# Rescheduling of the mixer phase: convolution tap buffer, late convolution tiles, stream row turns and the start of attention

A Trainium2 kernel in raw Bass, reviewed for correctness before it was run.

## The reference

~~~python
import jax, jax.numpy as jnp
from jax import lax
import numpy as np
D_MODEL = 1024
BATCH = 1
SEQ = 512
DEPTH = 2
DEC_BATCH = 8
DEC_SEQ = 16
PAST_LEN = 256
CHUNK = 64
N_HEADS = 8
HEAD_DIM = 64
ATT_W = N_HEADS * HEAD_DIM
IDX_HEADS = 4
IDX_DIM = 64
TOPK_MAX = 256
CONV_W = 512
CONV_K = 3
D_FF = 2816
Q_BLOCK = 64
ROPE_THETA = 10000.0
EPS = 1e-6
NEG = -1e30
IDX_SCALE = (IDX_DIM ** -0.5) * (IDX_HEADS ** -0.5)
IN_SIZES = (ATT_W, ATT_W, ATT_W, IDX_HEADS * IDX_DIM, IDX_DIM, IDX_HEADS, CONV_W, CONV_W, CONV_W, 2 * D_MODEL)
W_IN_COLS = sum(IN_SIZES)
kernel_name = 'dsa_shortconv_macaron_stream_step'
def rms_norm(x, g):
    xf = x.astype(jnp.float32)
    y = xf * lax.rsqrt(jnp.mean(xf * xf, axis=-1, keepdims=True) + EPS)
    return (y * g.astype(jnp.float32)).astype(x.dtype)
def half_swiglu(x, g, w_up, w_down):
    h = rms_norm(x, g)
    a, b = jnp.split(h @ w_up, 2, axis=-1)
    return x + 0.5 * ((jax.nn.silu(a) * b) @ w_down)
def rope(x, pos):
    half = x.shape[-1] // 2
    freqs = ROPE_THETA ** (-jnp.arange(half, dtype=jnp.float32) / half)
    ang = pos.astype(jnp.float32)[:, None] * freqs[None, :]
    cos = jnp.cos(ang)[:, None, :]
    sin = jnp.sin(ang)[:, None, :]
    xf = x.astype(jnp.float32)
    x1, x2 = xf[..., :half], xf[..., half:]
    return jnp.concatenate([x1 * cos - x2 * sin, x1 * sin + x2 * cos], axis=-1).astype(x.dtype)
def dsa_attend(q, qi, wi, k_all, v_all, ki_all, q_pos, k_pos, top_k):
    B = q.shape[0]
    s_idx = jnp.einsum('bthd,bsd->bths', qi, ki_all).astype(jnp.float32)
    score = jnp.einsum('bths,bth->bts', jax.nn.relu(s_idx), wi.astype(jnp.float32)) * IDX_SCALE
    q_chunk = q_pos // CHUNK
    k_chunk = k_pos // CHUNK
    adm = k_chunk[None, :] <= q_chunk[:, None]
    score = jnp.where(adm[None], score, NEG)
    _, idx = lax.top_k(score, top_k)
    valid = k_chunk[idx] <= q_chunk[None, :, None]
    bidx = jnp.arange(B)[:, None, None]
    k_sel = k_all[bidx, idx]
    v_sel = v_all[bidx, idx]
    logits = jnp.einsum('bthd,btkhd->bhtk', q, k_sel).astype(jnp.float32) * (HEAD_DIM ** -0.5)
    logits = jnp.where(valid[:, None], logits, NEG)
    p = jax.nn.softmax(logits, axis=-1).astype(v_sel.dtype)
    return jnp.einsum('bhtk,btkhd->bthd', p, v_sel)
def sparse_attention(q, qi, wi, k_all, v_all, ki_all, q_pos, k_pos, top_k):
    B, T = q.shape[0], q.shape[1]
    if T <= Q_BLOCK:
        return dsa_attend(q, qi, wi, k_all, v_all, ki_all, q_pos, k_pos, top_k)
    nb = T // Q_BLOCK
    def blk(a):
        return jnp.moveaxis(a.reshape((B, nb, Q_BLOCK) + a.shape[2:]), 1, 0)
    xs = (blk(q), blk(qi), blk(wi), q_pos.reshape(nb, Q_BLOCK))
    out = lax.map(lambda s: dsa_attend(s[0], s[1], s[2], k_all, v_all, ki_all, s[3], k_pos, top_k), xs)
    return jnp.moveaxis(out, 0, 1).reshape(B, T, N_HEADS, HEAD_DIM)
def split_cols(p):
    offs = []
    acc = 0
    for s in IN_SIZES[:-1]:
        acc += s
        offs.append(acc)
    return jnp.split(p, offs, axis=-1)
def layer(x, pos, k_past, v_past, ki_past, conv_past,
          ffn1_norm, ffn1_up, ffn1_down, mix_norm, w_in, conv_w, w_branch, w_out,
          ffn2_norm, ffn2_up, ffn2_down):
    B, T, _ = x.shape
    x = half_swiglu(x, ffn1_norm, ffn1_up, ffn1_down)
    h = rms_norm(x, mix_norm)
    q, k, v, qi, ki, wi, cb, cc, cx, gates = split_cols(h @ w_in)
    q = rope(q.reshape(B, T, N_HEADS, HEAD_DIM), pos)
    k = rope(k.reshape(B, T, N_HEADS, HEAD_DIM), pos)
    v = v.reshape(B, T, N_HEADS, HEAD_DIM)
    qi = rope(qi.reshape(B, T, IDX_HEADS, IDX_DIM), pos)
    ki = rope(ki[:, :, None, :], pos)[:, :, 0, :]
    u = cc * cx
    if k_past is None:
        k_all, v_all, ki_all = k, v, ki
        k_pos = pos
        conv_prev = jnp.zeros((B, CONV_K - 1, CONV_W), u.dtype)
    else:
        k_all = jnp.concatenate([k_past, k], axis=1)
        v_all = jnp.concatenate([v_past, v], axis=1)
        ki_all = jnp.concatenate([ki_past, ki], axis=1)
        k_pos = jnp.arange(k_all.shape[1])
        conv_prev = conv_past
    top_k = min(TOPK_MAX, k_all.shape[1] // 4)
    o_att = sparse_attention(q, qi, wi, k_all, v_all, ki_all, pos, k_pos, top_k).reshape(B, T, ATT_W)
    u_pad = jnp.concatenate([conv_prev, u], axis=1)
    y_conv = conv_w[0] * u_pad[:, 0:T]
    for j in range(1, CONV_K):
        y_conv = y_conv + conv_w[j] * u_pad[:, j:j + T]
    o_conv = cb * y_conv
    y_a = o_att @ w_branch[:ATT_W]
    y_b = o_conv @ w_branch[ATT_W:]
    g_a, g_b = jnp.split(jax.nn.sigmoid(gates), 2, axis=-1)
    x = x + (g_a * y_a + g_b * y_b) @ w_out
    x = half_swiglu(x, ffn2_norm, ffn2_up, ffn2_down)
    return x, k, v, ki, u_pad[:, -(CONV_K - 1):]
def setup_inputs(seed: int = 0) -> dict:
    key = jax.random.key(seed)
    ks = jax.random.split(key, 20)
    f = jnp.float32
    def w(k, shape, fan_in):
        return jax.random.normal(k, shape, f) * (fan_in ** -0.5)
    def gain(k, shape):
        return 1.0 + 0.01 * jax.random.normal(k, shape, f)
    return {
        'x_prompt': jax.random.normal(ks[0], (BATCH, SEQ, D_MODEL), f),
        'x_sample': jax.random.normal(ks[1], (DEC_BATCH, DEC_SEQ, D_MODEL), f),
        'cache_k': jax.random.normal(ks[2], (DEPTH, DEC_BATCH, PAST_LEN, N_HEADS, HEAD_DIM), f),
        'cache_v': jax.random.normal(ks[3], (DEPTH, DEC_BATCH, PAST_LEN, N_HEADS, HEAD_DIM), f),
        'cache_kidx': jax.random.normal(ks[4], (DEPTH, DEC_BATCH, PAST_LEN, IDX_DIM), f),
        'state_conv': jax.random.normal(ks[5], (DEPTH, DEC_BATCH, CONV_K - 1, CONV_W), f),
        'ffn1_norm': gain(ks[6], (DEPTH, D_MODEL)),
        'ffn1_up': w(ks[7], (DEPTH, D_MODEL, 2 * D_FF), D_MODEL),
        'ffn1_down': w(ks[8], (DEPTH, D_FF, D_MODEL), D_FF),
        'mix_norm': gain(ks[9], (DEPTH, D_MODEL)),
        'w_in': w(ks[10], (DEPTH, D_MODEL, W_IN_COLS), D_MODEL),
        'conv_w': w(ks[11], (DEPTH, CONV_K, CONV_W), CONV_K),
        'w_branch': w(ks[12], (DEPTH, ATT_W + CONV_W, D_MODEL), ATT_W),
        'w_out': w(ks[13], (DEPTH, D_MODEL, D_MODEL), D_MODEL),
        'ffn2_norm': gain(ks[14], (DEPTH, D_MODEL)),
        'ffn2_up': w(ks[15], (DEPTH, D_MODEL, 2 * D_FF), D_MODEL),
        'ffn2_down': w(ks[16], (DEPTH, D_FF, D_MODEL), D_FF),
        'final_norm': gain(ks[17], (D_MODEL,)),
    }
def reference(x_prompt, x_sample, cache_k, cache_v, cache_kidx, state_conv,
              ffn1_norm, ffn1_up, ffn1_down, mix_norm, w_in, conv_w, w_branch, w_out,
              ffn2_norm, ffn2_up, ffn2_down, final_norm):
    pos_p = jnp.arange(x_prompt.shape[1])
    pos_s = cache_k.shape[2] + jnp.arange(x_sample.shape[1])
    xp, xs = x_prompt, x_sample
    kp, vp, kip, cp = [], [], [], []
    kss, vss, kis, cs = [], [], [], []
    for i in range(DEPTH):
        wts = (ffn1_norm[i], ffn1_up[i], ffn1_down[i], mix_norm[i], w_in[i], conv_w[i],
               w_branch[i], w_out[i], ffn2_norm[i], ffn2_up[i], ffn2_down[i])
        xp, k1, v1, ki1, c1 = layer(xp, pos_p, None, None, None, None, *wts)
        xs, k2, v2, ki2, c2 = layer(xs, pos_s, cache_k[i], cache_v[i], cache_kidx[i], state_conv[i], *wts)
        kp.append(k1); vp.append(v1); kip.append(ki1); cp.append(c1)
        kss.append(k2); vss.append(v2); kis.append(ki2); cs.append(c2)
    y_prompt = rms_norm(xp, final_norm)
    y_sample = rms_norm(xs, final_norm)
    return (y_prompt, y_sample,
            jnp.stack(kp), jnp.stack(vp), jnp.stack(kip), jnp.stack(cp),
            jnp.stack(kss), jnp.stack(vss), jnp.stack(kis), jnp.stack(cs))
_drawn_inputs = setup_inputs
def setup_inputs(seed=0):
    import zlib
    import numpy as np
    out = dict(_drawn_inputs(seed))
    spreads = {}
    factors = {'ffn1_norm': 4.025,
     'ffn2_norm': 51.784,
     'final_norm': 188.797,
     'mix_norm': 3.648,
     'cache_k': 3.185,
     'cache_v': 4.357}
    for name, (base, spread) in spreads.items():
        noise = np.random.default_rng([zlib.crc32(name.encode()), seed]).standard_normal(out[name].shape)
        drawn = base * np.exp(spread * noise) if base else spread * noise
        out[name] = __import__('jax').numpy.asarray(drawn.astype(out[name].dtype))
    for name, factor in factors.items():
        out[name] = (out[name] * factor).astype(out[name].dtype)
    return out
~~~

## The kernel before

This version passed the check below.

Parts that the change does not touch are left out, as marked.

~~~python
from contextlib import ExitStack
import numpy as np
import concourse.bass as bass
from concourse import mybir
D_MODEL, SEQ, DEPTH, STREAMS, NEW, PAST = 1024, 512, 2, 8, 16, 256
HEADS, HD, ATT_W = 8, 64, 512
IDX_HEADS, CONV_W, D_FF = 4, 512, 2816
EPS = 1e-6
TOP_PROMPT = min(256, SEQ // 4)
TOP_STREAM = min(256, (PAST + NEW) // 4)
P = 128
T = SEQ + STREAMS * NEW
KEYS = PAST + NEW
HALF = T // 2
KB = D_MODEL // P
TT = T // P
FB = D_FF // P
GROUPS = [8, 7, 7]
AB = ATT_W // P
CB = CONV_W // P
FFN_TILES = 2 * FB + KB * len(GROUPS)
Q_AT, V_AT = 3, 3 + 2 * AB + 1
PROJ = V_AT + KB // 2 + 3 * CB
PROJ_RES = 3 + 2 * AB + 1 + 3 * CB
MIX_TILES = PROJ + 3 * KB + KB
FFN1_AT, MIX_AT, FFN2_AT = 0, FFN_TILES, FFN_TILES + MIX_TILES
GATE_AT = MIX_AT + PROJ
OUT_AT = GATE_AT + 3 * KB
TILES = 2 * FFN_TILES + MIX_TILES
MIX_RES, GATE_RES = FFN_TILES, FFN_TILES + PROJ_RES
OUT_RES, FFN2_RES = GATE_RES + 2 * KB, GATE_RES + 3 * KB
RESULTS = FFN2_RES + FFN_TILES
ALL_TILES = DEPTH * TILES
NEG = -1e30
TAKEN = -3.0e38
MASK = -float(2 ** 100)
IDX_UNITS = [(t, h) for t in (3, 2, 1) for h in range(IDX_HEADS)] + [(4, h) for h in range(IDX_HEADS)]
IDX_COLS = {1: 2 * P, 2: 3 * P, 3: 4 * P, 4: PAST + P}
SLOTS = IDX_COLS[4] + (-TOP_STREAM) % 8
ROUNDS = {1: TOP_PROMPT // 8, 2: TOP_PROMPT // 8, 3: TOP_PROMPT // 8, 4: (TOP_STREAM + 7) // 8}
NROUNDS = max(ROUNDS.values())
ATT_UNITS, ITEMS = [], []
# ... lines 43 to 48 left out
NU, NI, PAIRS = len(ATT_UNITS), len(ITEMS), HEADS // 2
ITEM_OF = [i for i, units in enumerate(ITEMS) for _ in units]
PROMPT_BEFORE = [sum(k == "prompt" for k, _, _ in ATT_UNITS[:u]) for u in range(NU)]
CONV_AT, CONV_RES = GATE_AT - 3 * CB, GATE_RES - 3 * CB
assert GATE_AT % 2 == TILES % 2 == RESULTS % 2 == MIX_AT % 2 == MIX_RES % 2 == CONV_AT % 2 == CONV_RES % 2 == 0
EARLY_CONV = 6
SPREAD_AFTER = 4
BEFORE_V = 5
LATE_CONV = 3 * CB - EARLY_CONV
PIECES = [[] for _ in range(NU + 3)]
# ... lines 59 to 61 left out
LATE_DONE = {_s: _t for _s in range(NU + 3) for _t, _c in PIECES[_s] if _c == KB - 1}
F = mybir.dt.float32
R = mybir.dt.float32r
B16 = mybir.dt.bfloat16
ALU = mybir.AluOpType
ACT = mybir.ActivationFunctionType
AX = mybir.AxisListType.X
def build(nc, wts, x_in, gains_in, cos_in, sin_in, ident_in, bmask_in, convw_in, state_in,
          kcache_in, vcache_in, kidx_in, y_out, k_out, v_out, ki_out, conv_out):
    ctx = ExitStack()
    with ctx:
# ... lines 73 to 121 left out
        wiT = at("wiT", [P, T], F, cache_at)
        scores = at("scores", [P, 9 * P], F, cache_at)
        s_scores = at("s_scores", [P, SLOTS], F, cache_at + 4 * 9 * P)
        ki_cache = at("ki_cache", [P, 4, PAST], F, cache_at + 4 * cache_words)
        qi_diag = at("qi_diag", [P, 2, P], F, cache_at + 4 * cache_words + 16 * PAST)
        assert 9 * P + SLOTS <= cache_words and 4 * PAST + 2 * P <= cache_words
        tmp, _ = new("tmp", [P, 3, T])
        prob, prob_at = new("prob", [P, 2, 4 * P])
        bmask_f = at("bmask_f", [P, P], F, prob_at)
        tap1 = at("tap1", [P, T], F, prob_at)
        prob3 = at("prob3", [P, 4 * P], F, mix_at + 10 * part)
        past = at("past", [P, CB + 1, STREAMS, 2], F, mix_at + 8 * part + 4096)
        probs = [prob[:, 0, :], prob[:, 1, :], prob3[:, :]]
        s_mask, _ = new("s_mask", [P, KEYS], B16)
        bmask, _ = new("bmask", [P, P], B16)
        ident, _ = new("ident", [P, P])
        ident_b, _ = new("ident_b", [P, P], B16)
        spread, _ = new("spread", [P, 2, HEADS, NEW], B16)
        ones, _ = new("ones", [P, 1])
# ... lines 141 to 144 left out
        tails, _ = new("tails", [P, CB, 2 + 2 * STREAMS])
        top8, _ = new("top8", [P, 4, 8])
        wi, _ = new("wi", [P, TT, IDX_HEADS])
        stats, _ = new("stats", [P, 3, TT])
        r_tok, _ = new("r_tok", [P, TT])
        neg_max, _ = new("neg_max", [P, 4])
        total, _ = new("total", [P, 4])
        inv, _ = new("inv", [P, 4])
        zero = total[:, 3:4]
        waited, _ = new("waited", [P, 4])
        lin = [ctx.enter_context(nc.psum_tensor(f"lin{i}", [P, 2, 512], F)) for i in range(2)]
        bank = ctx.enter_context(nc.psum_tensor("bank", [P, 4, 512], F))
        logit_banks = [bank[:, 0, :], bank[:, 1, :]]
        turn_banks = [bank[:, 2, :], lin[1][:, 1, :]]
        value_banks = [lin[1][:, 0, :]] + [bank[:, i, :] for i in range(4)]
        out_banks = [bank[:, 3, :], lin[1][:, 0, :]]
        def halves(ap):
            return ap.rearrange("p (a n) -> p a n", a=2)
        def res(slot):
            return lin[slot][:, :, 0:HALF]
        class Signal:
            def __init__(self, name, per_layer, ahead=0):
                self.sem = ctx.enter_context(nc.semaphore(name))
# ... lines 168 to 170 left out
        raw_in = [ctx.enter_context(nc.semaphore(f"raw_in{i}")) for i in range(2)]
        consts_in = ctx.enter_context(nc.semaphore("consts_in"))
        gains_landed = ctx.enter_context(nc.semaphore("gains_landed"))
        x_landed = [ctx.enter_context(nc.semaphore(f"x_landed{j}")) for j in range(KB)]
# ... lines 175 to 251 left out
        y_scaled = ctx.enter_context(nc.semaphore("y_scaled"))
        y_stored = ctx.enter_context(nc.semaphore("y_stored"))
        ident_in_place = ctx.enter_context(nc.semaphore("ident_in_place"))
        ones_set = ctx.enter_context(nc.semaphore("ones_set"))
        block = ctx.enter_context(nc.Block())
        NCONST = 2
# ... lines 258 to 273 left out
        def _(pool):
            def low(L, k, i=0, half=None):
                cols = slice(0, KB * P) if half is None else slice(half * KB * P // 2, (half + 1) * KB * P // 2)
                pool.wait_ge(hi_ready.sem, hi_ready.count(L, k + 1) + 2 * i)
# ... lines 278 to 288 left out
            def weigh_past(L, ct):
                st, sc, first = state[:, ct, :, :], past[:, ct, :, :], past[:, CB, :, 0:1]
                w = [convw[:, ct, i:i + 1].unsqueeze(2).to_broadcast([P, STREAMS, 2 - i]) for i in range(2)]
                if ct == 0:
                    pool.wait_ge(layer_in.sem, layer_in.count(L, 48))
                    pool.wait_ge(idx_products.sem, idx_products.count(L, len(IDX_UNITS)))
                else:
                    pool.wait_ge(conv_past.sem, conv_past.count(L, 4 * ct))
# ... lines 297 to 300 left out
            def convolve(L, ct):
                u0, u1, y = tmp[:, 1, :], tap1[:, :] if 3 * ct < EARLY_CONV else tmp[:, 0, :], tmp[:, 2, :]
                u0s, u1s, ys = [z[:, SEQ:T].rearrange("p (b t) -> p b t", t=NEW) for z in (u0, u1, y)]
                pool.wait_ge(conv_scaled.sem, conv_scaled.count(L, ct + 1))
                steps = [(y[:, 1:SEQ], u1[:, 0:SEQ - 1], 0), (ys[:, :, 1:NEW], u1s[:, :, 0:NEW - 1], 0),
                         (y[:, 2:SEQ], u0[:, 0:SEQ - 2], 1), (ys[:, :, 2:NEW], u0s[:, :, 0:NEW - 2], 2),
                         (ys[:, :, 0:2], past[:, ct, :, :], 4)]
                for out, src, after in steps:
                    if after:
                        pool.wait_ge(conv_step.sem, conv_step.count(L, 5 * ct + after))
                    if after == 4:
                        pool.wait_ge(conv_past.sem, conv_past.count(L, 4 * ct + 4))
                    nc.gpsimd.tensor_tensor(out, out, src, ALU.add).then_inc(conv_step.sem, 1)
            def gate_conv(L, ct):
                pool.wait_ge(conv_step.sem, conv_step.count(L, 5 * ct + 5))
                pool.wait_ge(evacuated.sem, evacuated.count(L, CONV_RES + 3 * ct + 3))
                nc.gpsimd.tensor_tensor(tmp[:, 2, :], tmp[:, 0, :], tmp[:, 2, :], ALU.mult).then_inc(conv_gated.sem, 1)
            with pool.Fori(0, DEPTH) as L:
                with pool.Fori(0, CONV_AT // 2) as i:
# ... lines 320 to 354 left out
        def _(pe):
            def passes(out, s, c, rhs_hi, rhs_lo, first, last):
# ... lines 357 to 361 left out
                return ins
            def linear(L, n, m, s, hi, lo, blocks=KB, before_last=None, out=None, after_block=None):
                out = res(s) if out is None else out
                pe.wait_ge(evacuated.sem, evacuated.count(L, m - 1))
# ... lines 366 to 412 left out
            def ffn(L, f, n0, m0):
                done = 0
                for nb in GROUPS:
# ... lines 416 to 424 left out
                    def last_hidden():
                        pe.wait_ge(g_ready.sem, g_ready.count(L, f * FB + done))
                    with pe.Fori(0, KB // 2) as i:
                        pe.wait_ge(g_ready.sem, g_ready.count(L, f * FB + done - 1))
                        for s in range(2):
                            linear(L, n0 + s + 2 * i, m0 + s + 2 * i, s, g_hi, g_lo, nb,
# ... lines 431 to 493 left out
            def weigh(L, item):
# ... lines 495 to 519 left out
                ins.then_inc(pv_done.sem, 1)
            def turn_rows(L, u):
                b = ATT_UNITS[u][1]
                pe.wait_ge(o_rows_out.sem, o_rows_out.count(L, b + 1))
# ... lines 524 to 526 left out
            with pe.Fori(0, DEPTH) as L:
# ... lines 528 to 530 left out
                units = iter(range(len(IDX_UNITS)))
                def proj(after_block=None):
                    nonlocal n, m
                    linear(L, n, m, n % 2, h_hi, h_lo, out=res(m % 2), after_block=after_block)
# ... lines 535 to 563 left out
                for _ in range(1 + AB):
                    proj()
                pe.wait_ge(relu_done.sem, relu_done.count(L, len(IDX_UNITS)))
                pe.wait_ge(evacuated.sem, evacuated.count(L, m - 1))
                for j in range(KB // 2):
                    value_tile(L, j)
                n, m = n + KB // 2, m + 1
                for _ in range(EARLY_CONV):
                    proj()
                pe.wait_ge(ident_in_place, 1)
                pe.wait_ge(masks_ready.sem, masks_ready.count(L, 1))
                pe.wait_ge(evacuated.sem, evacuated.count(L, m))
                for step in range(NU + 3):
                    if step < NU and step in (ITEMS[ITEM_OF[step]][0],):
                        logits(L, step)
                    def piece(tile, c):
                        n, m = CONV_AT + EARLY_CONV + tile, CONV_RES + EARLY_CONV + tile
                        if c == 0:
                            pe.wait_ge(evacuated.sem, evacuated.count(L, m))
                            pe.wait_ge(lo_ready.sem, lo_ready.count(L, n + 1))
                        ins = passes(res(0), n % 2, c, h_hi[:, c, :], h_lo[:, c, :], c == 0, c == KB - 1)
                        if c == KB - 1:
                            ins.then_inc(tile_done.sem, 1)
                    new_tile = bool(PIECES[step]) and PIECES[step][0][1] == 0
                    for tile, c in PIECES[step] if not new_tile else []:
                        piece(tile, c)
                    if 0 <= step - 2 < NU:
                        turn(L, step - 2)
                    if 0 <= step - 3 < NU and step - 3 == ITEMS[ITEM_OF[step - 3]][-1]:
                        weigh(L, ITEM_OF[step - 3])
                    for tile, c in PIECES[step] if new_tile else []:
                        piece(tile, c)
                    if step >= 4 and ATT_UNITS[step - 4][0] == "stream":
                        turn_rows(L, step - 4)
                with pe.Fori(0, KB // 2) as jj:
                    pe.wait_ge(evacuated.sem, evacuated.count(L, GATE_RES))
                    for j2 in range(2):
                        for s in range(2):
                            if s:
                                pe.wait_ge(o_kept.sem, o_kept.count(L, NI))
                            pe.wait_ge(evacuated.sem, evacuated.count(L, GATE_RES - 1 + 2 * j2 + s + 4 * jj))
                            ring = (3 * j2 + s) % 2
                            pe.wait_ge(lo_ready.sem, lo_ready.count(L, GATE_AT + 1 + 3 * j2 + s + 6 * jj))
# ... lines 607 to 630 left out
        def _(act):
            def split(L, k, i=0, step=2):
                s = k % 2
                act.wait_ge(tile_done.sem, L * TILES + (k - 1) + (step * i))
                act.wait_ge(raw_in[s], L * (8 * TILES) + 16 * (k // 2 + 1) + (8 * step) * i)
                nc.scalar.activation(w_hi[:, s, :], w_raw[:, s, :], ACT.Copy).then_inc(hi_ready.sem, 1)
            def norm_block(L, p, j):
                nc.scalar.activation(h_hi[:, j, :], x[:, j, :], ACT.Copy,
                                     scale=gain[:, j:j + 1]).then_inc(h_hi_done.sem, 1)
                if j:
                    act.wait_ge(acc_done.sem, acc_done.count(L, (p - 1) * KB + j))
# ... lines 642 to 651 left out
            def ffn(L, f, n0, m0):
                done = 0
                for g, nb in enumerate(GROUPS):
                    with act.Fori(0, nb) as i:
                        split(L, n0 + 2, i)
                        act.wait_ge(evacuated.sem, evacuated.count(L, m0 + 1 + 2 * i))
                        nc.scalar.activation(tmp[:, 1, :], tmp[:, 0, :], ACT.Silu).then_inc(silu_done.sem, 1)
                        split(L, n0 + 3, i)
                        act.wait_ge(evacuated.sem, evacuated.count(L, m0 + 2 + 2 * i))
                        nc.scalar.activation(g_hi[:, i, :], tmp[:, 2, :], ACT.Copy).then_inc(g_hi_done.sem, 1)
                    n0, m0, done = n0 + 2 * nb, m0 + 2 * nb, done + nb
                    if g < len(GROUPS) - 1:
# ... lines 664 to 669 left out
            def relu(L, u):
                n = IDX_COLS[IDX_UNITS[u][0]]
                act.wait_ge(idx_products.sem, idx_products.count(L, u + 1))
                if u >= 2:
                    act.wait_ge(idx_added.sem, idx_added.count(L, u - 1))
                nc.scalar.activation(prob[:, u % 2, 0:n], bank[:, u % 4, 0:n], ACT.Relu).then_inc(relu_done.sem, 1)
            def qi_hi(L, c):
# ... lines 677 to 694 left out
            def place_q(L, b):
# ... lines 696 to 704 left out
                nc.scalar.activation(spread[:, b % 2, :, :],
                                     ident_b[:, NEW * b:NEW * (b + 1)].unsqueeze(1).to_broadcast([P, HEADS, NEW]),
                                     ACT.Copy).then_inc(q_placed.sem, 1)
            def exps(L, u):
                p_ = probs[u % 3][:, 0:unit_columns(u)]
# ... lines 710 to 712 left out
            def take_turned(L, u):
                kind, a, h = ATT_UNITS[u]
                nb, item = blocks_of(u), ITEM_OF[u]
                src = turn_banks[u % 2][:, 0:nb * P]
                if kind == "stream":
                    if a:
                        act.wait_ge(pv_done.sem, pv_done.count(L, item - 2))
                    to = pT_s[:, 0:nb * P]
                else:
                    if item >= 4:
                        act.wait_ge(pv_done.sem, pv_done.count(L, item - 2))
                    to = pT[a][:, 0:nb, 0, h % 2, :]
                    src = src.rearrange("p (c q) -> p c q", q=P)
                act.wait_ge(turned.sem, turned.count(L, u + 1))
                nc.scalar.activation(to, src, ACT.Copy).then_inc(pT_hi.sem, 1)
            def split_kq(L, pair):
                if pair >= 2:
                    act.wait_ge(logits_done.sem, logits_done.count(L, 10 * (pair - 1)))
                nc.scalar.activation(k_hi[pair % 2][:, :], kT[:, pair, 0:SEQ], ACT.Copy)
                nc.scalar.activation(q_hi[pair % 2][:, :], qT[:, pair, 0:SEQ], ACT.Copy).then_inc(kq_hi.sem, 1)
            def split_v(L, pair):
                if pair >= 2:
                    act.wait_ge(pv_done.sem, pv_done.count(L, 6 * (pair - 1)))
                nc.scalar.activation(v_hi[pair % 2][:, :, :], v_sb[:, 0:4, pair * P:(pair + 1) * P],
                                     ACT.Copy).then_inc(v_hi_done.sem, 1)
            def take_rows(L, u):
                b = ATT_UNITS[u][1]
# ... lines 740 to 743 left out
                nc.scalar.activation(o_rows[:, :], out_banks[ITEM_OF[u] % 2][:, 0:P], ACT.Copy,
                                     scale=inv[:, 3:4]).then_inc(o_rows_out.sem, 1)
            act.dma_start(gains[:, :], gains_in).then_inc(gains_landed, 16)
            def first_split(s):
                act.wait_ge(raw_in[s], 16)
                nc.scalar.activation(w_hi[:, s, :], w_raw[:, s, :], ACT.Copy).then_inc(hi_ready.sem, 1)
            first_split(0)
            act.wait_ge(armed.sem, armed.count(0, 0))
# ... lines 752 to 757 left out
            with act.Fori(0, DEPTH) as L:
                ffn(L, 0, FFN1_AT, 0)
                act.dma_start(convw[:, :, :], convw_in[L]).then_inc(layer_in.sem, 16)
                act.dma_start(state[:, :, :, :], state_in[L]).then_inc(layer_in.sem, 16)
                act.dma_start(ki_cache[:, :, :], kidx_in[L]).then_inc(layer_in.sem, 16)
# ... lines 763 to 765 left out
                def swap_halves():
# ... lines 767 to 777 left out
                    if ki:
                        nc.scalar.activation(halves(wiT[64:64 + IDX_HEADS, :]), src[64:64 + IDX_HEADS],
                                             ACT.Copy).then_inc(swapped.sem, 1)
                    else:
                        ins.then_inc(swapped.sem, 1)
                    turns += 1
                def conv_hi(ct):
                    act.wait_ge(conv_gated.sem, conv_gated.count(L, ct + 1))
                    nc.scalar.activation(g_hi[:, AB + ct, :], tmp[:, 2, :], ACT.Copy).then_inc(o_conv_hi.sem, 1)
                def conv_result(n, m):
                    ct, what = divmod(n - CONV_AT, 3)
                    if what == 1:
                        act.wait_ge(evacuated.sem, evacuated.count(L, m + 1))
                        nc.scalar.activation(tails[:, ct, 0:2], tmp[:, 1, SEQ - 2:SEQ], ACT.Copy)
                        nc.scalar.activation(
                            tails[:, ct, 2:].rearrange("p (b t) -> p b t", t=2),
                            tmp[:, 1, SEQ:T].rearrange("p (b t) -> p b t", t=NEW)[:, :, NEW - 2:NEW],
                            ACT.Copy).then_inc(tails_kept.sem, 1)
                        if ct:
                            act.wait_ge(o_conv_lo.sem, o_conv_lo.count(L, ct))
                        act.wait_ge(tails_kept.sem, tails_kept.count(L, ct + 1))
                        early = 3 * ct < EARLY_CONV
                        if early:
                            act.wait_ge(idx_added.sem, idx_added.count(L, len(IDX_UNITS)))
                        if early and ct:
                            act.wait_ge(conv_step.sem, conv_step.count(L, 5 * ct))
                        for to, tap in ((tmp[:, 2, :], 2), (tap1[:, :] if early else tmp[:, 0, :], 1), (tmp[:, 1, :], 0)):
                            ins = nc.scalar.activation(to, tmp[:, 1, :], ACT.Copy, scale=convw[:, ct, tap:tap + 1])
                        ins.then_inc(conv_scaled.sem, 1)
                    if what == 0 and ct:
                        conv_hi(ct - 1)
                def turn_of(n):
                    if n == MIX_AT + 2:
                        qi_hi(L, 0)
                        qi_hi(L, 1)
                    if n == MIX_AT + 4:
                        act.wait_ge(roped.sem, roped.count(L, 3))
                        nc.scalar.activation(ki_hi[:, :], kiT[:, :], ACT.Copy).then_inc(idx_hi.sem, 1)
                    if n == MIX_AT + Q_AT + 2:
                        for u in range(8):
                            relu(L, u)
                    if n == MIX_AT + Q_AT + 3:
# ... lines 820 to 824 left out
                        for h in range(IDX_HEADS):
                            relu(L, 12 + h)
                            if h + 2 < IDX_HEADS:
                                place_qi(L, h + 2)
                        act.dma_start(ki_out[L], kiT[0:64, :]).then_inc(stored.sem, 16)
                for what in (["rope"] * 3 + ["half", "rope"] + ["rope"] * (2 * AB - 1) + ["v"] * (KB // 2)
                             + ["conv"] * EARLY_CONV):
                    turn_of(n)
                    if n == MIX_AT + V_AT:
                        act.wait_ge(idx_products.sem, idx_products.count(L, len(IDX_UNITS)))
                        load_cache(L, 0)
                    if n == CONV_AT + 2:
                        act.wait_ge(v_scaled.sem, v_scaled.count(L, 1))
                        act.dma_start(k_out[L], kT[:, :, :]).then_inc(stored.sem, 16)
                        act.dma_start(v_out[L], v_sb[:, :, :]).then_inc(stored.sem, 16)
                        split_kq(L, 0)
                        split_v(L, 0)
# ... lines 842 to 845 left out
                    if what == "rope":
                        swap_halves()
                    if what == "conv":
                        conv_result(n, m)
                    n += 1
                    m += {"rope": 1, "conv": 1, "half": 0, "v": 0}[what]
                    if n == MIX_AT + V_AT + KB // 2:
                        m += 1
                act.wait_ge(masks_ready.sem, masks_ready.count(L, 1))
                act.wait_ge(conv_step.sem, conv_step.count(L, 5 * (EARLY_CONV // 3)))
                load_cache(L, 1)
                for step in range(NU + 4):
                    if 0 <= step - 4 < NU and ATT_UNITS[step - 4][0] == "stream":
                        take_rows(L, step - 4)
                    if 0 <= step - 2 < NU:
                        take_turned(L, step - 2)
                    if step < NU:
                        kind, b, _ = ATT_UNITS[step]
                        exps(L, step)
                        if kind == "stream" and b + 1 < STREAMS:
                            place_q(L, b + 1)
                        if step % 10 == 3 and step // 10 + 1 < PAIRS:
                            split_kq(L, step // 10 + 1)
                        if step % 10 == 6 and step // 10 + 1 < PAIRS:
                            split_v(L, step // 10 + 1)
                    if step % 5 == 4 and step // 5 + 2 < STREAMS:
                        act.wait_ge(pv_done.sem, pv_done.count(L, 3 * (step // 5) + 1))
                        load_cache(L, step // 5 + 2)
                    for tile, c in PIECES[step] if step < NU + 3 else []:
                        if c == KB - 1:
                            split(L, CONV_AT + EARLY_CONV + tile + 2)
                            conv_result(CONV_AT + EARLY_CONV + tile, CONV_RES + EARLY_CONV + tile)
                conv_hi(CB - 1)
                act.wait_ge(tails_kept.sem, tails_kept.count(L, CB))
                act.dma_start(conv_out[L], tails[:, :, :]).then_inc(tails_stored.sem, 16)
                act.wait_ge(o_conv_lo.sem, o_conv_lo.count(L, CB))
                act.dma_start(cos_t[:, :], cos_in).then_inc(tables_in.sem, 16)
                act.wait_ge(o_kept.sem, o_kept.count(L, NI))
                act.dma_start(sin_t[:, :], sin_in).then_inc(tables_in.sem, 16)
                for c in range(AB):
                    nc.scalar.activation(g_hi[:, c, :], qT[:, c, :], ACT.Copy).then_inc(o_att_hi.sem, 1)
                with act.Fori(0, KB // 2) as jj:
                    for j2 in range(2):
                        for s in range(2):
                            split(L, GATE_AT + 3 * j2 + s + 2, jj, 6)
                            act.wait_ge(evacuated.sem, evacuated.count(L, GATE_RES + 1 + 2 * j2 + s + 4 * jj))
                            nc.scalar.activation(tmp[:, s, :], tmp[:, s, :], ACT.Sigmoid).then_inc(gate_done.sem, 1)
                        split(L, GATE_AT + 3 * j2 + 4, jj, 6)
                        act.wait_ge(mixed.sem, mixed.count(L, 3 * j2 + 3 + 6 * jj))
                        nc.scalar.activation(m_hi[:, 2 * jj + j2, :], tmp[:, 2, :], ACT.Copy).then_inc(m_hi_done.sem, 1)
                closing(L, OUT_AT, OUT_RES, 2)
                act.wait_ge(tails_stored.sem, tails_stored.count(L, 16))
# ... lines 898 to 903 left out
        def _(dve):
            def leave(L, n, m, s, out, scaled_by, factor=None):
                dve.wait_ge(tile_done.sem, tile_done.count(L, n + 1))
                if factor is None:
# ... lines 908 to 956 left out
            def ffn(L, f, n0, m0):
                done = 0
                for g, nb in enumerate(GROUPS):
                    k = f * FB + done
                    if done == 0:
                        take_r(L, (0, 2)[f])
                        dve.wait_ge(r_ready.sem, r_ready.count(L, (0, 2)[f]))
                        nc.vector.memset(waited[:, 0:1], 0.0)
                    with dve.Fori(0, nb) as i:
                        leave(L, n0 + 2 * i, m0, 0, tmp[:, 0, :], r[:, :])
                        dve.wait_ge(silu_done.sem, silu_done.count(L, k + 1 + i))
                        nc.vector.tensor_tensor(tmp[:, 1, :], tmp[:, 1, :], r[:, :], ALU.mult).then_inc(silu_scaled.sem, 1)
                        dve.wait_ge(silu_scaled.sem, silu_scaled.count(L, k + 1 + i))
                        leave(L, n0 + 1 + 2 * i, m0, 1, tmp[:, 2, :], tmp[:, 1, :])
# ... lines 971 to 990 left out
            def add_head(L, u):
# ... lines 992 to 997 left out
                else:
                    dve.wait_ge(idx_added.sem, idx_added.count(L, u))
                    ins = nc.vector.scalar_tensor_tensor(out=scores_of(t), in0=part_, scalar=weight,
                                                         in1=scores_of(t), op0=ALU.mult, op1=ALU.add)
                ins.then_inc(idx_added.sem, 1)
            def in_round(k):
                return [(t, s_scores[:, :] if t == 4 else scores_of(t)) for t in (3, 2, 1, 4) if k < ROUNDS[t]]
            def find_top(L, k):
                if k:
                    dve.wait_ge(top_taken.sem, top_taken.count(L, k))
                else:
                    dve.wait_ge(scores_ready.sem, scores_ready.count(L, 1))
                nc.vector.memset(waited[:, 0:1], 0.0)
                for t, left in in_round(k):
                    ins = nc.vector.max(top8[:, t - 1, :], left)
                ins.then_inc(top_found.sem, 1)
            def take_top(L, k):
                dve.wait_ge(top_found.sem, top_found.count(L, k + 1))
                nc.vector.memset(waited[:, 0:1], 0.0)
                for t, left in in_round(k):
                    ins = nc.vector.match_replace(left, top8[:, t - 1, :], left, TAKEN)
# ... lines 1019 to 1053 left out
            def row_max(L, u):
# ... lines 1055 to 1059 left out
                dve.wait_ge(logits_done.sem, logits_done.count(L, u + 1))
                nc.vector.memset(waited[:, 1 + u % 3:2 + u % 3], 0.0)
                nc.vector.tensor_tensor_reduce(probs[u % 3][:, 0:n], logit_banks[u % 2][:, 0:n], mask, -1.0, 3.0e38,
                                               ALU.add, ALU.min,
                                               neg_max[:, u % 3:u % 3 + 1]).then_inc(max_done.sem, 1)
            def invert(L, u):
# ... lines 1066 to 1069 left out
                dve.wait_ge(exp_done.sem, exp_done.count(L, u + 1))
                nc.vector.reciprocal(inv[:, to:to + 1], total[:, u % 3:u % 3 + 1]).then_inc(inv_done.sem, 1)
                if kind == "stream":
                    strip = strips[:, b % 2, :]
# ... lines 1074 to 1094 left out
            def pT_lo(L, u):
# ... lines 1096 to 1098 left out
                nc.vector.tensor_tensor(pT[a][:, 0:nb, 1, h % 2, :],
                                        turn_banks[u % 2][:, 0:nb * P].rearrange("p (c q) -> p c q", q=P),
                                        pT[a][:, 0:nb, 0, h % 2, :].bitcast(F), ALU.subtract).then_inc(pT_split.sem, 1)
            def lo_kq(L, pair):
                dve.wait_ge(kq_hi.sem, kq_hi.count(L, pair + 1))
                nc.vector.tensor_tensor(k_lo[:, pair, 0:SEQ], kT[:, pair, 0:SEQ], k_hi[pair % 2][:, :].bitcast(F),
# ... lines 1105 to 1112 left out
            nc.vector.memset(ones[:, :], 1.0).then_inc(evacuated.sem, 1)
            nc.vector.memset(zero[:, :], 0.0).then_inc(evacuated.sem, 1)
            nc.vector.memset(neg_max[:, :], 0.0).then_inc(mixed.sem, 1)
            dve.wait_ge(evacuated.sem, 2)
            nc.vector.memset(waited[:, 0:1], 0.0).then_inc(ones_set, 1)
            dve.wait_ge(ones_set, 1)
            dve.wait_ge(gains_landed, 16)
# ... lines 1120 to 1127 left out
            with dve.Fori(0, DEPTH) as L:
# ... lines 1129 to 1135 left out
                turns = 0
                def rope_next(out, factor=None, between=None):
                    nonlocal m, turns
                    rope_result(L, m, out, turns, factor, between)
# ... lines 1140 to 1180 left out
                rope_next(qT[:, 2, :], HD ** -0.5)
                dve.wait_ge(idx_added.sem, idx_added.count(L, 16))
                for t in (1, 2, 3):
                    nc.vector.memset(scores_of(t)[0:64, IDX_COLS[t] - 64:IDX_COLS[t]], NEG)
# ... lines 1185 to 1210 left out
                m += 1
                def conv_result(n, m, s):
                    ct, what = divmod(n - CONV_AT, 3)
                    if what == 0:
# ... lines 1215 to 1224 left out
                    else:
                        if 3 * ct >= EARLY_CONV:
                            dve.wait_ge(conv_step.sem, conv_step.count(L, 5 * ct + 2))
                        else:
                            dve.wait_ge(evacuated.sem, evacuated.count(L, m))
                        leave(L, n, m, s, tmp[:, 0, :], r[:, :])
                def conv_lo(ct):
                    dve.wait_ge(o_conv_hi.sem, o_conv_hi.count(L, ct + 1))
                    nc.vector.tensor_tensor(g_lo[:, AB + ct, :], tmp[:, 2, :], g_hi[:, AB + ct, :].bitcast(F),
                                            ALU.subtract).then_inc(o_conv_lo.sem, 1)
                for tile in range(EARLY_CONV):
                    if tile == EARLY_CONV - 1:
                        dve.wait_ge(stored.sem, stored.count(L, 48))
                        lo_kq(L, 0)
                    conv_result(n, m, m % 2)
                    n, m = n + 1, m + 1
                    if tile % 3 == 0 and tile:
                        conv_lo(tile // 3 - 1)
                    for _ in range(2 if (n - 1 - CONV_AT) % 3 == 0 else 1):
                        if k < NROUNDS:
                            choose_round(L, k)
                            k += 1
                    if k == NROUNDS:
                        k += 1
                        masks_from_scores(L)
                dve.wait_ge(conv_step.sem, conv_step.count(L, 5 * (EARLY_CONV // 3)))
                for step in range(NU + 4):
                    done = [tile + EARLY_CONV for tile, c in (PIECES[step] if step < NU + 3 else []) if c == KB - 1]
                    if step < NU:
                        row_max(L, step)
                    if step == 0:
                        lo_v(L, 0)
                    if 0 <= step - 1 < NU:
                        invert(L, step - 1)
                    for tile in done:
                        conv_result(CONV_AT + tile, CONV_RES + tile, 0)
                    if 0 <= step - 2 < NU and ATT_UNITS[step - 2][0] == "prompt":
                        pT_lo(L, step - 2)
                    if step % 10 == 4 and step // 10 + 1 < PAIRS:
                        lo_kq(L, step // 10 + 1)
                    if step % 10 == 7 and step // 10 + 1 < PAIRS:
                        lo_v(L, step // 10 + 1)
                    if 0 <= step - 5 < NU and ATT_UNITS[step - 5][0] == "stream":
                        keep_out(L, step - 5)
                    if 0 <= step - 4 < NU and ATT_UNITS[step - 4][0] == "prompt" and step - 4 == ITEMS[ITEM_OF[step - 4]][-1]:
                        keep_out(L, step - 4)
                    for tile in done:
                        if tile % 3 == 0:
                            conv_lo(tile // 3 - 1)
                conv_lo(CB - 1)
                for c in range(AB):
                    dve.wait_ge(o_att_hi.sem, o_att_hi.count(L, c + 1))
                    nc.vector.tensor_tensor(g_lo[:, c, :], qT[:, c, :], g_hi[:, c, :].bitcast(F),
                                            ALU.subtract).then_inc(o_att_lo.sem, 1)
                with dve.Fori(0, KB // 2) as jj:
                    for j2 in range(2):
                        for s in range(2):
                            leave(L, GATE_AT + 3 * j2 + s + 6 * jj, 0, s, tmp[:, s, :], r[:, :])
# ... lines 1283 to 1288 left out
                        dve.wait_ge(mixed.sem, mixed.count(L, 3 * j2 + 2 + 6 * jj))
                        nc.vector.tensor_tensor(tmp[:, 2, :], tmp[:, 0, :], tmp[:, 1, :], ALU.add).then_inc(mixed.sem, 1)
                        dve.wait_ge(m_hi_done.sem, m_hi_done.count(L, j2 + 1 + 2 * jj))
                        nc.vector.tensor_tensor(m_lo[:, 2 * jj + j2, :], tmp[:, 2, :],
# ... lines 1293 to 1305 left out
def kernel(x_prompt, x_sample, cache_k, cache_v, cache_kidx, state_conv, ffn1_norm, ffn1_up, ffn1_down,
# ... lines 1307 to 1368 left out
    pos = np.concatenate([np.arange(SEQ), np.tile(PAST + np.arange(NEW), STREAMS)]).astype(f32)
    angle = (pos[None, :] * freqs[:, None]).astype(f32).astype(np.float64)
    cos = np.tile(np.cos(angle), (4, 1)).astype(f32)
    sin = np.tile(np.concatenate([-np.sin(angle), np.sin(angle)]), (2, 1)).astype(f32)
# ... lines 1373 to 1394 left out
    for name, v_ in arrays.items():
        maps[name] = np.ascontiguousarray(v_)
        args.append(nc.dram_tensor(name, v_.shape, F, kind="ExternalInput").ap())
    for name, shape in outs.items():
        args.append(nc.dram_tensor(name, shape, F, kind="ExternalOutput").ap())
# ... lines 1400 to 1413 left out
~~~

## The change

The change lets attention begin before the early short-convolution tiles have drained. It moves the early tap buffer `tap1` out of the probability buffer into the idle start of `g_hi`, and replaces the two blanket `conv_step` waits with one narrow wait where `pT[3]` first takes that space. ScalarE's weight splits and convolution scaling for the late tiles are spread over the three attention steps after each tile completes. The stream row transposes move behind the next logits, the first `lo_kq` moves behind the last early convolution tile, and a one-column `Exp` warms the activation table.

~~~diff
--- before.py
+++ after.py
@@ -127,9 +127,9 @@
         assert 9 * P + SLOTS <= cache_words and 4 * PAST + 2 * P <= cache_words
         tmp, _ = new("tmp", [P, 3, T])
         prob, prob_at = new("prob", [P, 2, 4 * P])
         bmask_f = at("bmask_f", [P, P], F, prob_at)
-        tap1 = at("tap1", [P, T], F, prob_at)
+        tap1 = at("tap1", [P, T], F, g_hi_at)
         prob3 = at("prob3", [P, 4 * P], F, mix_at + 10 * part)
         past = at("past", [P, CB + 1, STREAMS, 2], F, mix_at + 8 * part + 4096)
         probs = [prob[:, 0, :], prob[:, 1, :], prob3[:, :]]
         s_mask, _ = new("s_mask", [P, KEYS], B16)
@@ -150,9 +150,10 @@
         neg_max, _ = new("neg_max", [P, 4])
         total, _ = new("total", [P, 4])
         inv, _ = new("inv", [P, 4])
         zero = total[:, 3:4]
-        waited, _ = new("waited", [P, 4])
+        waited, _ = new("waited", [P, 6])
+        warm = waited[:, 4:5]
         lin = [ctx.enter_context(nc.psum_tensor(f"lin{i}", [P, 2, 512], F)) for i in range(2)]
         bank = ctx.enter_context(nc.psum_tensor("bank", [P, 4, 512], F))
         logit_banks = [bank[:, 0, :], bank[:, 1, :]]
         turn_banks = [bank[:, 2, :], lin[1][:, 1, :]]
@@ -575,8 +576,10 @@
                 pe.wait_ge(evacuated.sem, evacuated.count(L, m))
                 for step in range(NU + 3):
                     if step < NU and step in (ITEMS[ITEM_OF[step]][0],):
                         logits(L, step)
+                    if 0 <= step - 5 < NU and ATT_UNITS[step - 5][0] == "stream":
+                        turn_rows(L, step - 5)
                     def piece(tile, c):
                         n, m = CONV_AT + EARLY_CONV + tile, CONV_RES + EARLY_CONV + tile
                         if c == 0:
                             pe.wait_ge(evacuated.sem, evacuated.count(L, m))
@@ -592,10 +595,8 @@
                     if 0 <= step - 3 < NU and step - 3 == ITEMS[ITEM_OF[step - 3]][-1]:
                         weigh(L, ITEM_OF[step - 3])
                     for tile, c in PIECES[step] if new_tile else []:
                         piece(tile, c)
-                    if step >= 4 and ATT_UNITS[step - 4][0] == "stream":
-                        turn_rows(L, step - 4)
                 with pe.Fori(0, KB // 2) as jj:
                     pe.wait_ge(evacuated.sem, evacuated.count(L, GATE_RES))
                     for j2 in range(2):
                         for s in range(2):
@@ -720,8 +721,10 @@
                     to = pT_s[:, 0:nb * P]
                 else:
                     if item >= 4:
                         act.wait_ge(pv_done.sem, pv_done.count(L, item - 2))
+                    elif a == 3:
+                        act.wait_ge(conv_step.sem, conv_step.count(L, 5 * (EARLY_CONV // 3)))
                     to = pT[a][:, 0:nb, 0, h % 2, :]
                     src = src.rearrange("p (c q) -> p c q", q=P)
                 act.wait_ge(turned.sem, turned.count(L, u + 1))
                 nc.scalar.activation(to, src, ACT.Copy).then_inc(pT_hi.sem, 1)
@@ -783,11 +786,13 @@
                     turns += 1
                 def conv_hi(ct):
                     act.wait_ge(conv_gated.sem, conv_gated.count(L, ct + 1))
                     nc.scalar.activation(g_hi[:, AB + ct, :], tmp[:, 2, :], ACT.Copy).then_inc(o_conv_hi.sem, 1)
-                def conv_result(n, m):
+                def conv_result(n, m, part_=None):
                     ct, what = divmod(n - CONV_AT, 3)
-                    if what == 1:
+                    early = 3 * ct < EARLY_CONV
+                    taps = ((tmp[:, 2, :], 2), (tap1[:, :] if early else tmp[:, 0, :], 1), (tmp[:, 1, :], 0))
+                    if what == 1 and part_ != 1:
                         act.wait_ge(evacuated.sem, evacuated.count(L, m + 1))
                         nc.scalar.activation(tails[:, ct, 0:2], tmp[:, 1, SEQ - 2:SEQ], ACT.Copy)
                         nc.scalar.activation(
                             tails[:, ct, 2:].rearrange("p (b t) -> p b t", t=2),
@@ -795,17 +800,17 @@
                             ACT.Copy).then_inc(tails_kept.sem, 1)
                         if ct:
                             act.wait_ge(o_conv_lo.sem, o_conv_lo.count(L, ct))
                         act.wait_ge(tails_kept.sem, tails_kept.count(L, ct + 1))
-                        early = 3 * ct < EARLY_CONV
-                        if early:
-                            act.wait_ge(idx_added.sem, idx_added.count(L, len(IDX_UNITS)))
                         if early and ct:
                             act.wait_ge(conv_step.sem, conv_step.count(L, 5 * ct))
-                        for to, tap in ((tmp[:, 2, :], 2), (tap1[:, :] if early else tmp[:, 0, :], 1), (tmp[:, 1, :], 0)):
-                            ins = nc.scalar.activation(to, tmp[:, 1, :], ACT.Copy, scale=convw[:, ct, tap:tap + 1])
-                        ins.then_inc(conv_scaled.sem, 1)
-                    if what == 0 and ct:
+                        for to, tap in taps[:2]:
+                            nc.scalar.activation(to, tmp[:, 1, :], ACT.Copy, scale=convw[:, ct, tap:tap + 1])
+                    if what == 1 and part_ != 0:
+                        to, tap = taps[2]
+                        nc.scalar.activation(to, tmp[:, 1, :], ACT.Copy,
+                                             scale=convw[:, ct, tap:tap + 1]).then_inc(conv_scaled.sem, 1)
+                    if what == 0 and ct and part_ != 1:
                         conv_hi(ct - 1)
                 def turn_of(n):
                     if n == MIX_AT + 2:
                         qi_hi(L, 0)
@@ -851,10 +856,10 @@
                     m += {"rope": 1, "conv": 1, "half": 0, "v": 0}[what]
                     if n == MIX_AT + V_AT + KB // 2:
                         m += 1
                 act.wait_ge(masks_ready.sem, masks_ready.count(L, 1))
-                act.wait_ge(conv_step.sem, conv_step.count(L, 5 * (EARLY_CONV // 3)))
                 load_cache(L, 1)
+                nc.scalar.activation(warm, zero, ACT.Exp)
                 for step in range(NU + 4):
                     if 0 <= step - 4 < NU and ATT_UNITS[step - 4][0] == "stream":
                         take_rows(L, step - 4)
                     if 0 <= step - 2 < NU:
@@ -870,12 +875,14 @@
                             split_v(L, step // 10 + 1)
                     if step % 5 == 4 and step // 5 + 2 < STREAMS:
                         act.wait_ge(pv_done.sem, pv_done.count(L, 3 * (step // 5) + 1))
                         load_cache(L, step // 5 + 2)
-                    for tile, c in PIECES[step] if step < NU + 3 else []:
-                        if c == KB - 1:
-                            split(L, CONV_AT + EARLY_CONV + tile + 2)
-                            conv_result(CONV_AT + EARLY_CONV + tile, CONV_RES + EARLY_CONV + tile)
+                    if step - 1 in LATE_DONE:
+                        split(L, CONV_AT + EARLY_CONV + LATE_DONE[step - 1] + 2)
+                    if step - 2 in LATE_DONE:
+                        conv_result(CONV_AT + EARLY_CONV + LATE_DONE[step - 2], CONV_RES + EARLY_CONV + LATE_DONE[step - 2], 0)
+                    if step - 3 in LATE_DONE:
+                        conv_result(CONV_AT + EARLY_CONV + LATE_DONE[step - 3], CONV_RES + EARLY_CONV + LATE_DONE[step - 3], 1)
                 conv_hi(CB - 1)
                 act.wait_ge(tails_kept.sem, tails_kept.count(L, CB))
                 act.dma_start(conv_out[L], tails[:, :, :]).then_inc(tails_stored.sem, 16)
                 act.wait_ge(o_conv_lo.sem, o_conv_lo.count(L, CB))
@@ -1232,11 +1239,8 @@
                     dve.wait_ge(o_conv_hi.sem, o_conv_hi.count(L, ct + 1))
                     nc.vector.tensor_tensor(g_lo[:, AB + ct, :], tmp[:, 2, :], g_hi[:, AB + ct, :].bitcast(F),
                                             ALU.subtract).then_inc(o_conv_lo.sem, 1)
                 for tile in range(EARLY_CONV):
-                    if tile == EARLY_CONV - 1:
-                        dve.wait_ge(stored.sem, stored.count(L, 48))
-                        lo_kq(L, 0)
                     conv_result(n, m, m % 2)
                     n, m = n + 1, m + 1
                     if tile % 3 == 0 and tile:
                         conv_lo(tile // 3 - 1)
@@ -1246,9 +1250,10 @@
                             k += 1
                     if k == NROUNDS:
                         k += 1
                         masks_from_scores(L)
-                dve.wait_ge(conv_step.sem, conv_step.count(L, 5 * (EARLY_CONV // 3)))
+                dve.wait_ge(stored.sem, stored.count(L, 48))
+                lo_kq(L, 0)
                 for step in range(NU + 4):
                     done = [tile + EARLY_CONV for tile, c in (PIECES[step] if step < NU + 3 else []) if c == KB - 1]
                     if step < NU:
                         row_max(L, step)
@@ -1267,11 +1272,10 @@
                     if 0 <= step - 5 < NU and ATT_UNITS[step - 5][0] == "stream":
                         keep_out(L, step - 5)
                     if 0 <= step - 4 < NU and ATT_UNITS[step - 4][0] == "prompt" and step - 4 == ITEMS[ITEM_OF[step - 4]][-1]:
                         keep_out(L, step - 4)
-                    for tile in done:
-                        if tile % 3 == 0:
-                            conv_lo(tile // 3 - 1)
+                    if step - 3 in LATE_DONE and LATE_DONE[step - 3] % 3 == 0:
+                        conv_lo((EARLY_CONV + LATE_DONE[step - 3]) // 3 - 1)
                 conv_lo(CB - 1)
                 for c in range(AB):
                     dve.wait_ge(o_att_hi.sem, o_att_hi.count(L, c + 1))
                     nc.vector.tensor_tensor(g_lo[:, c, :], qT[:, c, :], g_hi[:, c, :].bitcast(F),
~~~

## The check

The check is the build for the chip, then a run in the instruction-level simulator with its race detector on. The run must end, and the outputs must be finite and agree with the reference within bounds. The ways it can end:

A. it passes
B. a data race: two accesses to the same memory (SBUF, PSUM or DRAM) that nothing orders, a PSUM bank conflict among them
C. a semaphore race: a wait that different increments can meet, or an increment or clear that is not ordered with a wait and can change what the wait sees
D. deadlock or hang: instructions wait on each other for ever, whether the build finds the cycle, the simulator stops, or the run times out
E. NaN or inf turns up in an output or on the way
F. wrong values: finite, but they differ from the reference by more than the check allows
G. a read of memory that was never written or still holds another tile's data, or an access out of bounds
H. the build refuses the kernel: no space, an operand or instruction that the hardware rules do not allow, or a check of the builder such as low-precision accumulation
I. the chip stops the program with an error

## The review, before the run

**`tap1` in `g_hi[:, 0, :]` (least trust).** ACT writes it twice, at ct=0 and ct=1, and Pool reads it in `convolve`.
- Before the first write: the removed `idx_added` wait guarded `prob`, which `tap1` no longer touches. If hidden index operands live in `g_hi`, PE's reads are closed for ACT by the `idx_products` wait at `n == MIX_AT + V_AT`, before any conv tile.
- Between writes: `conv_step.count(L, 5 * ct)` remains for early ct=1.
- After: `pT` takes the space. `pT[3]` is 4·2·2·128 = 2048 words, `tap1` is 640, and `g_hi[0:4]` is 2560. The conv outputs start at `AB`, so they are clear.
- The new `elif a == 3` wait for `conv_step` 10 is on ACT, before the `pT[3]` high half is written. `pT_lo` subtracts that half, so it should follow through `pT_hi`.
- This holds if block 3 is among items 1 and 2 and no other early `pT` block reaches the first 640 words sooner. Both definitions are hidden. A wrong layout would be a race.

**`prob` and the removed `conv_step` waits.** `row_max` and `exps` now write `prob` without the `conv_step` wait for Pool's `convolve`, which no longer reads it. DVE's relu reads precede `row_max` in its own order, with its `idx_added` wait for all 16 units between them. `past` ends 4416 bytes after `mix_at + 8*part`. With `part` = 2560 bytes, `prob3` starts at 5120, so they are disjoint. `load_cache(L, 1)` still follows `masks_ready`.

**Late conv counts.** There are 48 pieces. If they spread evenly over steps 4 to 42, tiles finish near steps 9, 16, 22, 29, 35 and 42.
- ACT loops to step 43, so the last split (done+1 = 43) runs. The last what==1 tile closes at about 38.
- ACT keeps the order split(t+2), conv(t), split(t+3), so Pool's `low`/`convolve` sequence sees the order it had before.
- DVE's what==2 tile waits for `conv_step` 5ct+2. That needs ACT part 1 at d1+3, while DVE waits at d2, about d1+6. A spacing under 3 would deadlock; none is expected.
- `conv_hi(1)` is at d0+2, `conv_lo(1)` at d0+3, and ACT's `o_conv_lo` 2 wait at d1+2. There is no cycle, and the same holds for ct=3.
- Each signal still gets one increment per ct. `part_=None` runs all three scalings, 0 the first two, 1 the last with `conv_scaled`.
- `tmp[:, 1, :]` stays intact between the parts, since the next DVE tile writes `tmp[:, 0, :]` and only after `conv_step`.

**`turn_rows`.** It moves from the end of step u+4 to after the logits of step u+5. Its order against `turn`, `weigh` and the pieces is unchanged; only the next logits swap with it.
- The `load_cache` and `pT_s` waits put stream units at u = 5b. The last is 35, turned at step 40, inside `range(NU + 3)`.
- DVE runs `row_max(5b+5)` before `keep_out(5b)`, so those logits never depended on `keep_out` of this turn.
- `weigh` of the next item with the same bank parity comes at step 5b+7.

**`lo_kq(L, 0)`.** It still follows `stored` 48 (ki, k and v stores, 16 each). That wait also precedes `lo_v(L, 0)` in DVE order. Moving it later changes no count.

**Warm `Exp`.** `zero` is `total[:, 3:4]`, set at start and ordered by `evacuated`. `exps` totals use columns 0 to 2. `warm` is column 4, while DVE memsets use columns 0 to 3. Two more words per partition is a small space risk.

**ACT's new wait as a hang.** Pool reaches `conv_step` 10 with splits through CONV_AT+7. The old code already waited for this before the loop with the same splits issued, so the later wait can be met.

**Numerics.** The operations and operands are unchanged; only placement and order move.

Chances: A 73, B 12, C 1, D 7, E 1, F 2, G 1, H 3, I 0.
Forecast: A.

## The result

The version passed the check. It also gave the right result on a Trainium2 chip.

## An earlier try

An earlier version of this change read memory that it had not written, or went out of bounds:

~~~text
RuntimeError: Attempt to read data for sbuf tensor waited_120 (id: 77) accessed memory that's uninitialized
~~~

From that version to this one:

~~~diff
--- before.py
+++ after.py
@@ -146,19 +146,19 @@
         top8, _ = new("top8", [P, 4, 8])
         wi, _ = new("wi", [P, TT, IDX_HEADS])
         stats, _ = new("stats", [P, 3, TT])
         r_tok, _ = new("r_tok", [P, TT])
         neg_max, _ = new("neg_max", [P, 4])
         total, _ = new("total", [P, 4])
         inv, _ = new("inv", [P, 4])
         zero = total[:, 3:4]
         waited, _ = new("waited", [P, 6])
-        warm = waited[:, 4:6]
+        warm = waited[:, 4:5]
         lin = [ctx.enter_context(nc.psum_tensor(f"lin{i}", [P, 2, 512], F)) for i in range(2)]
         bank = ctx.enter_context(nc.psum_tensor("bank", [P, 4, 512], F))
         logit_banks = [bank[:, 0, :], bank[:, 1, :]]
         turn_banks = [bank[:, 2, :], lin[1][:, 1, :]]
         value_banks = [lin[1][:, 0, :]] + [bank[:, i, :] for i in range(4)]
         out_banks = [bank[:, 3, :], lin[1][:, 0, :]]
         def halves(ap):
             return ap.rearrange("p (a n) -> p a n", a=2)
         def res(slot):
@@ -852,19 +852,19 @@
                         swap_halves()
                     if what == "conv":
                         conv_result(n, m)
                     n += 1
                     m += {"rope": 1, "conv": 1, "half": 0, "v": 0}[what]
                     if n == MIX_AT + V_AT + KB // 2:
                         m += 1
                 act.wait_ge(masks_ready.sem, masks_ready.count(L, 1))
                 load_cache(L, 1)
-                nc.scalar.activation(warm[:, 1:2], warm[:, 0:1], ACT.Exp)
+                nc.scalar.activation(warm, zero, ACT.Exp)
                 for step in range(NU + 4):
                     if 0 <= step - 4 < NU and ATT_UNITS[step - 4][0] == "stream":
                         take_rows(L, step - 4)
                     if 0 <= step - 2 < NU:
                         take_turned(L, step - 2)
                     if step < NU:
                         kind, b, _ = ATT_UNITS[step]
                         exps(L, step)
                         if kind == "stream" and b + 1 < STREAMS:
~~~

## Which parts matter

Each of these was run through the same check:

- the change without its part at lines 799 to 857 (from `early = 3 * ct < EARLY_CONV`) of the kernel before: failed with a data race ("RaceCondition: Single-core race (core 0) / WRITE(g_hi_52) without proper synchronization with prior op WRITE(g_hi_52) which is Activation instruction #310, but this WRITE is only synchronized with Activation instructions through #306. / Prior Instruction I-6120 : ACT Activation wait:S[conv_gated]>=R[Activation_tmp_5979] out=[dt.float32r@g_hi_52_set+3200:[[5120, 128], [1, 640]]] in=[dt.float32@tmp_96_set+1280:[[1920, 128], [1, 640]], 0, 1, 0] func=ActivationFunctionType.Copy  update:S[o_conv_hi]++1")
- the change without its part at lines 1250 to 1273 (from `dve.wait_ge(conv_step.sem, conv_step.count(L, 5 * (EARLY_CONV // 3)))`) of the kernel before: failed with a data race ("RaceCondition: Single-core race (core 0) / WRITE(v_lo_77) without proper synchronization with prior op READ(v_sb_74) that updates stored to 48, but this WRITE only waited on stored >= 16. The prior op is SDMA packets on HWDGE queue of Activation (qActDynamicHW) engines 0,1,2,3,4,5,6,7,8,9,10,11,12,13,14,15 (#8 on engine 0). / Prior Instruction I-5947 : ACT DMACopy out=[dt.float32@v_out_set:R[Activation_tmp_5944][[2560, 128], [1, 2560]], R64[Activation_bcreg1_lo:Activation_bcreg1_hi]] in=[dt.float32@v_sb_74_set:[[2560, 128], [1, 2560]], R64[Activation_bcr")

## Why

**The warm-up `Exp`.** The earlier try decides this one. There `warm` was `waited[:, 4:6]`, and the instruction read `warm[:, 0:1]`. DVE's printed memsets of `waited` reach column 0 and, through `waited[:, 1 + u % 3:2 + u % 3]`, columns 1 to 3. Column 4 was therefore a source without a writer, and the simulator stopped on `waited_120`. The passing version only writes column 4 and reads `zero`, which is `total[:, 3:4]`. `nc.vector.memset(zero[:, :], 0.0)` sets that at the start, and `u % 3` keeps the unit totals off it.

**The two-part `conv_result`.** Each late tile but the last now calls it twice, two and three steps after its last piece. Three guards keep one effect per tile:
- `part_ != 1` on the tails and first two taps;
- `part_ != 0` on the last tap;
- `if what == 0 and ct and part_ != 1` on `conv_hi`.

The run without lines 799 to 857 kept the two calls but restored the old `if what == 0 and ct:`, along with the old tap loop and ACT's blanket wait, so `conv_hi` ran twice per late first tile. The reported prior write waits on `conv_gated` and starts at word 3200 of a 5120-word row. That is slot 5 of 640 words, `g_hi[:, AB + 1, :]`, which is `conv_hi(1)`, called for late tile 0. The second writer is not printed; a repeat of `conv_hi(1)` one step later fits. A second call would also have raised `o_conv_hi` too often.

With the guards, each layer has four `conv_hi`: one in the early loop, two late, and one after the loop. It also has four `conv_scaled`: two from `part_=None` and two from part 1.

**The `stored` wait.** The new `dve.wait_ge(stored.sem, stored.count(L, 48))` stands after the masks and before the attention loop. It guards more than `lo_kq(L, 0)`. In the run without lines 1250 to 1273 both were gone, because their old place had also been removed. Nothing then ordered the write of `v_lo` after the `v_out` store's read of `v_sb`; only `stored >= 16` had been waited. So `v_lo` shares bytes with `v_sb`, and the 48 covers `lo_v(L, 0)` at step 0.

**`conv_lo` three steps late.** In DVE's order, `conv_lo(1)` now follows `row_max` of step d0+3, where d0 is the step that ends late tile 0. ACT issues `conv_hi(1)` in step d0+2, after `exps` of that step. Left in step d0, DVE would wait there for ACT. ACT would first need `exps(d0 + 1)`, whose `row_max` comes later on DVE. If `exps` waits for `max_done`, that is a deadlock. Not run alone: the second ablation also restored this placement but stopped on the race.

**`tap1` over `g_hi`.** It fills words 0 to 639, and the conv slots begin at 4 × 640 = 2560. Early tap 1 is written again only after `conv_step.count(L, 5 * ct)`. The new `elif a == 3` wait for count 10 holds ACT's high half of `pT[3]` until Pool has finished `convolve` for both early `ct`. `prob` no longer shares bytes with `tap1`, Pool's source in `convolve`, so both blanket waits could go. Leaving out only the `elif` wait was not run. The layout of `pT` and the item order stand in left-out lines, so the pass supports this place but does not isolate it.

**`turn_rows`.** Stream unit u is now turned at step u+5, after that step's logits. Taking the stream units as u = 5b, the last is 35, turned at step 40 of 43. DVE runs `row_max` before `keep_out` in the same step, so its `row_max` of those logits is not queued behind `keep_out` of the turned unit; the waits inside `logits` are left out. Leaving this move out was not run.

## On a chip

This version also gave the right result on a Trainium2 chip, so correctness is not left to the simulator alone, though how many runs that was is not shown. The Trainium skill's page "PSUM — Partial Sum Buffer" says engines that meet in one bank and quadrant at once raise an error and mostly read wrong data, which depends on overlap in time. Whether the warm-up hides the table load that "ScalarE: Activation LUTs" describes, and whether the kernel got faster, rests on nothing shown.

## The review in hindsight

The forecast was right. The deciding steps were the count "Each signal still gets one increment per ct" and the remark that the `stored` wait "also precedes `lo_v(L, 0)` in DVE order". The two ablations failed in those areas: a doubled `conv_hi`, and `v_lo` written without order after the `v_out` store.

The reading of the warm-up was sound as well. It placed `warm` at column 4, outside DVE's memsets, and found the source `zero` initialised; the earlier try had failed because its source, column 4 of `waited`, was not.

Two small gaps remain. The count was stated without quoting `if what == 0 and ct and part_ != 1`, the line that keeps `conv_hi` single. The `conv_lo` placement was closed with "There is no cycle", without saying that its old place at step d0 appears to close one. The doubt about `tap1` was rightly tied to left-out definitions; the pass answers it, but no run isolates the new wait.

## What to carry to other kernels

When a helper is split into parts that are called at different times, list every side effect in it and check that exactly one part performs each; here a run that lacked the guard on `conv_hi`, among other lines, stopped on a race on `g_hi`. When a wait is moved or dropped, list every later access it was ordering, including writes to buffers that share bytes with a store still in flight, because the `stored` wait also protected `v_lo`. A warm-up activation whose result nobody uses still needs an initialised source.
